# A change to a kernel

A Trainium2 kernel in raw Bass. Each change is traced through the code before it is run; then its result is given, and at the end why.

## The inputs

From the reference program:

~~~python
D_MODEL = 1024
BATCH = 1
SEQ = 1024
DEPTH = 1
CHUNK = 64
Q_BLOCK = 128
HEAD_DIM = 64
N_HEADS_A = 8
N_HEADS_B = 8
IDX_HEADS = 8
IDX_DIM = 64
TOPK_MAX = 256
ROPE_DIM = HEAD_DIM // 4
ROPE_THETA = 500000.0
N_GROUPS = 4
EXPERTS_PER_GROUP = 8
N_EXPERTS = N_GROUPS * EXPERTS_PER_GROUP
TOPK_IN_GROUP = 2
D_EXPERT = 512
EXPERT_BLOCK = 128
RMS_EPS = 1e-6
NEG_INF = -1e30
ATTN_SCALE = HEAD_DIM ** -0.5
IDX_SCALE = IDX_DIM ** -0.5
W_IN_SPLITS = (N_HEADS_A * HEAD_DIM, HEAD_DIM, HEAD_DIM, IDX_HEADS * IDX_DIM, IDX_DIM, IDX_HEADS,
               N_HEADS_B * HEAD_DIM, N_HEADS_B * HEAD_DIM, N_HEADS_B * HEAD_DIM, N_HEADS_B,
               D_MODEL, D_MODEL)
W_IN_COLS = sum(W_IN_SPLITS)
kernel_name = 'hybrid_dsa_fox_hiermoe_adaln_block'
_drawn_inputs = setup_inputs
def setup_inputs(seed: int = 0) -> dict:
    key = jax.random.key(seed)
    ks = jax.random.split(key, 24)
    L, D = DEPTH, D_MODEL
    def nrm(k, shape, scale):
        return jax.random.normal(k, shape, jnp.float32) * scale
    x = nrm(ks[0], (BATCH, SEQ, D), 1.0)
    c = nrm(ks[1], (BATCH, D), 1.0)
    start = jax.random.randint(ks[2], (BATCH, 1), 0, 64, dtype=jnp.int32) * CHUNK
    positions = (start + jnp.arange(SEQ, dtype=jnp.int32)[None, :]).astype(jnp.int32)
    return {
        'x': x,
        'c': c,
        'positions': positions,
        'w_mod': nrm(ks[3], (L, D, 6 * D), D ** -0.5),
        'b_mod': nrm(ks[4], (L, 6 * D), 0.02),
        'g_mix': 1.0 + nrm(ks[5], (L, D), 0.02),
        'w_in': nrm(ks[6], (L, D, W_IN_COLS), D ** -0.5),
        'b_forget': 2.0 + nrm(ks[7], (L, N_HEADS_B), 0.5),
        'w_out_a': nrm(ks[8], (L, N_HEADS_A * HEAD_DIM, D), (N_HEADS_A * HEAD_DIM) ** -0.5),
        'w_out_b': nrm(ks[9], (L, N_HEADS_B * HEAD_DIM, D), (N_HEADS_B * HEAD_DIM) ** -0.5),
        'w_out': nrm(ks[10], (L, D, D), D ** -0.5),
        'g_ffn': 1.0 + nrm(ks[11], (L, D), 0.02),
        'w_group': nrm(ks[12], (L, D, N_GROUPS), D ** -0.5),
        'b_group': nrm(ks[13], (L, N_GROUPS), 0.01),
        'w_router': nrm(ks[14], (L, D, N_EXPERTS), D ** -0.5),
        'b_router': nrm(ks[15], (L, N_EXPERTS), 0.01),
        'w_e_gate': nrm(ks[16], (L, N_EXPERTS, D, D_EXPERT), D ** -0.5),
        'w_e_up': nrm(ks[17], (L, N_EXPERTS, D, D_EXPERT), D ** -0.5),
        'w_e_down': nrm(ks[18], (L, N_EXPERTS, D_EXPERT, D), D_EXPERT ** -0.5),
        'g_final': 1.0 + nrm(ks[19], (D,), 0.02),
    }
def setup_inputs(seed=0):
    import zlib
    import numpy as np
    out = dict(_drawn_inputs(seed))
    spreads = {}
    factors = {'b_group': 6.754, 'b_router': 4.293, 'g_final': 2.839}
    for name, (base, spread) in spreads.items():
        noise = np.random.default_rng([zlib.crc32(name.encode()), seed]).standard_normal(out[name].shape)
        drawn = base * np.exp(spread * noise) if base else spread * noise
        out[name] = __import__('jax').numpy.asarray(drawn.astype(out[name].dtype))
    for name, factor in factors.items():
        out[name] = (out[name] * factor).astype(out[name].dtype)
    return out
~~~

## The kernel

This version passes the check below. Parts that the changes do not touch are left out, as marked.

~~~python
from contextlib import ExitStack
import numpy as np
import concourse.bass as bass
from concourse import mybir
F32 = mybir.dt.float32
F32R = mybir.dt.float32r
BF16 = mybir.dt.bfloat16
F16 = mybir.dt.float16
I32 = mybir.dt.int32
ALU = mybir.AluOpType
ACT = mybir.ActivationFunctionType
AX = mybir.AxisListType
ds = bass.ds
P = 128
D = 1024
S = 1024
KT = D // P
TT = S // P
HD = 64
NH = 8
PAIRS = NH // 2
ROPE = HD // 4
# ... lines 23 to 45 left out
U = 1024
# ... lines 47 to 57 left out
N_B, N_U = PAIRS * TT, 2 * PAIRS * TT
TILES = [b for _, _, b in UNITS[N_B:N_B + TT]]
LEAD = 3
# ... lines 61 to 67 left out
MOD_AT = N_B - TT
A2_AT = N_B + TT + 4
N_G = NT * KT
SPLIT_AT = {N_B + 14 + j: ("o", j) for j in range(6)}
SPLIT_AT.update({N_B + 20 + j: ("h", (2, 3, 0, 1)[j]) for j in range(4)})
SPLIT_AT[N_U - TT + 2] = ("o", 6)
SPLIT_LAST = {N_U - 3: (4,), N_U - 2: (5, 6), N_U - 1: (7,)}
# ... lines 75 to 81 left out
def key_groups(n):
    b = UNITS[n][2]
    return [range(k, min(k + 2, b + 1)) for k in range(0, b + 1, 2)]
GROUP_AT = [0]
TURN_AT = [0]
for _n in range(N_U):
    GROUP_AT.append(GROUP_AT[-1] + len(key_groups(_n)))
    TURN_AT.append(TURN_AT[-1] + len(key_groups(_n)) + (N_B - TT < _n <= N_B))
def qa_turn_at(i):
    return TURN_AT[N_B - TT + 2 + i] - 1
FIRST_OF_THREE = N_B + 1
def turn_bank(k):
    k -= TURN_AT[FIRST_OF_THREE]
    return (7, 4 + TURN_AT[FIRST_OF_THREE] % 2, 5 - TURN_AT[FIRST_OF_THREE] % 2)[k % 3] if k >= 0 else 4 + (k + TURN_AT[FIRST_OF_THREE]) % 2
def copied_before(k):
    since = k - TURN_AT[FIRST_OF_THREE]
# ... lines 98 to 113 left out
def build(nc, x, c, positions, w_mod, b_mod, g_mix, w_in, b_forget, w_out_a, w_out_b, w_out, g_ffn,
# ... lines 115 to 123 left out
    with ExitStack() as ctx:
# ... lines 125 to 141 left out
        ps = ctx.enter_context(nc.psum_tensor("ps", [P, 8, 512], F32))
# ... lines 143 to 174 left out
        va = at(20.5, 512, [TT, HD])
        relu = [at(30, U), at(31, U)]
        qtm = [at(32, 512, [NH, HD]), at(32.5, 512, [NH, HD])]
# ... lines 178 to 207 left out
        oT = [[at(u, U) for u in us] for us in o_at]
# ... lines 209 to 212 left out
        atm = [at(41 + z / 2, 512, [NH, HD]) for z in range(2)]
# ... lines 214 to 368 left out
        pt_copied = sem("pt_copied")
        pv_done = sem("pv_done")
        o_done = sem("o_done")
        wqa_in = sem("wqa_in")
        qa_ps = sem("qa_ps")
        qa_tm = sem("qa_tm")
        qa_rope = sem("qa_rope")
        qa_half = sem("qa_half")
        c_in = sem("c_in")
        x_in = [sem(f"x_in{t}") for t in range(TT)]
        mod_in = [sem(f"mod_in{k}") for k in range(4)]
        wi_in = [sem(f"wi_in{k}") for k in range(2)]
        stand = sem("stand")
        consts = sem("consts")
        freq_ok = sem("freq_ok")
        pool_chain = sem("pool_chain")
        dve_chain = sem("dve_chain")
        silu_e = sem("silu_e")
        sil_ok = sem("sil_ok")
        p_in = sem("p_in")
        mrow_ps = sem("mrow_ps")
        mrow_ok = sem("mrow_ok")
        ssq_ok = sem("ssq_ok")
        ms_ok = sem("ms_ok")
        sqrt_ok = sem("sqrt_ok")
        xn_ok = sem("xn_ok")
        acc_ok = sem("acc_ok")
        modp_ok = sem("modp_ok")
        mod1_ok = sem("mod1_ok")
        xt_ps = sem("xt_ps")
        xt_act = sem("xt_act")
        xt_dve = sem("xt_dve")
        ang_ok = sem("ang_ok")
        sin_ok = sem("sin_ok")
        ip_ps = sem("ip_ps")
        q_copied = sem("q_copied")
        k_spread = sem("k_spread")
        rope_ok = sem("rope_ok")
        it_ps = sem("it_ps")
        it_copied = sem("it_copied")
        f_ready = sem("f_ready")
        f_exp = sem("f_exp")
        f_ln = sem("f_ln")
        f_pre = sem("f_pre")
        cum_ps = sem("cum_ps")
        cum_sb = sem("cum_sb")
        cumt_ps = sem("cumt_ps")
        cumt_sb = sem("cumt_sb")
        cum_out = sem("cum_out")
        rel_ps = sem("rel_ps")
        relu_ok = sem("relu_ok")
        score_ok = sem("score_ok")
# ... lines 421 to 426 stand in the diff
        @block.sync
        def _(sp):
            sp.dma_start(rows_c[0:KT, :], c.rearrange("o (t p) -> (o t) p", p=P)).then_inc(c_in, 16)
            for t in range(TT):
                sp.dma_start(xs[:, t, :], x_v[t]).then_inc(x_in[t], 16)
            sp.dma_start(rows_bg[0:16, :], b_mod[0, 0:2 * D].rearrange("(t p) -> t p", p=P)).then_inc(p_in, 16)
            sp.dma_start(rows_bg[16:24, :], g_mix[0].rearrange("(t p) -> t p", p=P)).then_inc(p_in, 16)
            sp.dma_start(rows_p[0:TT, :], positions[0].rearrange("(t p) -> t p", p=P)).then_inc(p_in, 16)
            sp.dma_start(bfb, b_forget[0:1, :].to_broadcast([P, NH])).then_inc(p_in, 16)
            for k in range(4):
                sp.dma_start(mod1[k], w_mod_v[:, k % 2 * 4:k % 2 * 4 + 4, k // 2 * D:(k // 2 + 1) * D]).then_inc(mod_in[k], 16)
            for k in range(2):
                kts = slice(4 * k, 4 * k + 4)
                sp.dma_start(wcat[:, kts, 0:W_F], w_in_v[:, kts, C_KA:C_KA + W_F]).then_inc(wi_in[k], 16)
            sp.dma_start(wcat[:, :, W_F:W_N], w_in_v[:, :, C_F:C_F + NH], allow_slow_non_contiguous=True).then_inc(bmb_in, 16)
            sp.dma_start(wB[0], w_in_v[:, :, C_QB:C_QB + P]).then_inc(wb_in[0], 16)
            sp.wait_ge(xt_ps, 16)
            sp.wait_ge(modp_ok, 1)
            for n in range(4, 12):
                if n == 6:
                    sp.wait_ge(consts, 4)
                    sp.dma_start(at(45, 4 * U)[0:1, :], b_mod[0:1, 2 * D:6 * D]).then_inc(c_in, 16)
                if n >= 6:
                    sp.wait_ge(acc_ok, n - 3)
                sp.dma_start(mod2[n % 2], w_mod_v[:, :, n * 512:(n + 1) * 512]).then_inc(mod_in[n % 2], 16)
            for j in range(1, 3):
                if j == 1:
                    sp.wait_ge(ip_ps, TT)
                else:
                    sp.wait_ge(acc_ok, 10)
                sp.dma_start(wB[j], w_in_v[:, :, (C_QB, C_KB, C_VB)[j]:(C_QB, C_KB, C_VB)[j] + P]).then_inc(wb_in[j], 16)
            for kt in range(0, KT, 2):
                sp.dma_start((at(8, 3 * U, [6, 512]) if kt < 6 else at(50, U, [2, 512]))[:, kt % 6:kt % 6 + 2, :],
                             w_in_v[:, kt:kt + 2, C_QA:C_QA + 512]).then_inc(wqa_in, 16)
            sp.wait_ge(cumt_sb, 1)
            sp.dma_start(cum_d, cumT[0:NH, :]).then_inc(cum_out, 16)
            sp.wait_ge(cum_out, 16)
            def bias_rows(p):
                for z in range(2):
                    sp.dma_start(bias[p % 2][z], cum_d[2 * p + z:2 * p + z + 1, :].to_broadcast([P, S])).then_inc(row_in[p % 2], 16)
            def weights_b(p, j):
                col = (C_QB, C_KB, C_VB)[j] + p * P
                sp.dma_start(wB[j], w_in_v[:, :, col:col + P]).then_inc(wb_in[j], 16)
            sp.wait_ge(rel_ps, N_IU)
            bias_rows(0)
            bias_rows(1)
            for p in range(PAIRS - 1):
                for j in range(2):
                    sp.wait_ge(pj_ps, 6 * p + 2 * j + 2)
                    weights_b(p + 1, j)
                if p >= 1:
                    sp.wait_ge(lg_done, 2 * TT * p)
# ... lines 479 to 481 left out
            sp.wait_ge(lg_done, 2 * (N_B + TT))
# ... lines 483 to 557 left out
        def _(pool):
# ... lines 559 to 579 left out
            for t in range(TT):
# ... lines 581 to 583 left out
                for j, col in enumerate((P_KI, P_KA)):
                    for z in range(2):
                        chain.up(pool.tensor_copy(ktm[t % 2][:, j, z * HD + ROPE:(z + 1) * HD],
                                                  kraw[t % 2][:, col + ROPE:col + HD]))
                chain.up(pool.tensor_copy(va[:, t, :], kraw[t % 2][:, P_VA:P_VA + HD]))
# ... lines 589 to 595 left out
            for n in range(N_B):
# ... lines 597 to 659 left out
        def _(act):
# ... lines 661 to 667 left out
            def turned_x(t):
                act.wait_ge(xt_ps, 2 * t + 1)
                act.activation(hT[:, 0:4, t * P:(t + 1) * P], ps[:, 2 * t % 6, :].rearrange("p (j m) -> p j m", j=4), ACT.Copy).then_inc(xt_act, 1)
# ... lines 671 to 679 left out
            for i, bank in enumerate((6, 4)):
                act.wait_ge(mrow_ps, i + 3)
                act.activation(mrow[i][0:1, :], ps[0:1, bank, :], ACT.Copy).then_inc(mrow_ok, 1)
# ... lines 683 to 690 left out
            def project_out(t):
# ... lines 692 to 698 left out
                act.activation(kraw[t % 2][:, P_KI:P_KA], second[:, W_KI - 512:W_N - 512], ACT.Copy).then_inc(q_copied, 1)
                act.activation(kraw[t % 2][:, P_KA:P_N], first[:, W_KA:W_QI], ACT.Copy).then_inc(q_copied, 1)
                act.activation(q_rows[:, 0:512 - W_QI], first[:, W_QI:512], ACT.Copy).then_inc(q_copied, 1)
                act.activation(q_rows[:, 512 - W_QI:512], second[:, 0:W_KI - 512], ACT.Copy).then_inc(q_copied, 1)
            def turned_out(t):
                act.wait_ge(it_ps, t + 1)
                act.activation(qiT[:, :, t * P:(t + 1) * P], ps[:, 4 + t % 2, :].rearrange("p (j m) -> p j m", j=4),
                               ACT.Copy).then_inc(it_copied, 1)
                act.activation(kT[:, :, t * P:(t + 1) * P], ps[:, 6 + t % 2, 0:2 * P].rearrange("p (j m) -> p j m", j=2),
                               ACT.Copy).then_inc(it_copied, 1)
# ... lines 709 to 717 left out
            def positive(n):
# ... lines 719 to 723 left out
                act.activation(relu[n % 2][:, 0:w], ps[:, b:b + 2, :].rearrange("p a b -> p (a b)")[:, 0:w], ACT.Relu,
                               scale=float(HD ** -0.5)).then_inc(relu_ok, 1)
            def pj_evac(p, g):
# ... lines 727 to 734 left out
                bank = FIRST_BANK[g] if p == 0 and g < 4 else 7
                act.activation(dst, ps[:, bank, :], ACT.Copy, scale=float(HD ** -0.5) if j == 1 else 1.0).then_inc(pj_out, 1)
            def exps(n):
                b = UNITS[n][2]
                for z in range(2):
                    buf, u = logits(n)[z][:, 0:WB[b]], 2 * (n % TT) + z
                    act.wait_ge(lg_done, 2 * n + z + 1)
                    act.activation(buf, buf, ACT.Exp, bias=nmax[:, u:u + 1], scale=-1.0, accum_out=rs[:, u:u + 1]).then_inc(p_done, 1)
            def scaled(n, z):
                b = UNITS[n][2]
                buf, u = logits(n)[z][:, 0:WB[b]], 2 * (n % TT) + z
                act.wait_ge(r_ok, n + 1)
                act.activation(buf, buf, ACT.Copy, scale=rinv[:, u:u + 1]).then_inc(n_done, 1)
            def turned(n, f):
                g, k, keys = GROUP_AT[n] + f, TURN_AT[n] + f, key_groups(n)[f]
                act.wait_ge(t_done, k + 1)
                if g >= 4:
                    act.wait_ge(pv_done, g - 3)
                act.activation(pT_of(n, g)[:, 0:2 * len(keys) * P], ps[:, turn_bank(k), 0:2 * len(keys) * P], ACT.Copy).then_inc(pt_copied, 1)
            def broadcast(n):
                act.wait_ge(mbc_ps, n + 1)
                act.activation(acc[2 + n // 2][:, n % 2 * 512:n % 2 * 512 + 512], ps[:, 7, :], ACT.Copy).then_inc(mbc_ok, 1)
            def qa_copy(i):
                act.wait_ge(qa_ps, i + 1)
                if i >= 2:
                    act.wait_ge(t_done, qa_turn_at(i - 2) + 1)
                act.activation(atm[i % 2].rearrange("p h d -> p (h d)"), ps[:, 7, :], ACT.Copy).then_inc(qa_tm, 1)
            def qa_turned(i):
                k, t = qa_turn_at(i), TILES[i]
                act.wait_ge(t_done, k + 1)
                turned_q = ps[:, 4 + k % 2, :].rearrange("p (j m) -> p j m", j=4)
                act.activation(qaT[0][:, :, t * P:(t + 1) * P], turned_q[:, 0:2], ACT.Copy).then_inc(qa_half, 1)
                act.activation(qaT[1][:, :, t * P:(t + 1) * P], turned_q[:, 2:4], ACT.Copy).then_inc(pt_copied, 1)
            def high_o(j, half):
                g, kt = O_ORDER[j]
                if half == 0:
                    act.wait_ge(lg_done, 2 * (N_B + TT))
                    act.wait_ge(o_done, N_B if g == 1 else N_B + (kt + 1) * TT)
                act.activation(o_hi[g][kt], oT[g][kt][:, half * 512:half * 512 + 512], ACT.Copy).then_inc(hhi_ok, 1)
            def high(kt, half):
                if half == 0:
                    act.wait_ge(lg_done, 2 * (N_B + 2 * TT) if kt < 4 else 2 * N_U)
                act.activation(h_hi[half][kt], hT[:, kt, half * 512:half * 512 + 512], ACT.Copy).then_inc(hhi_ok, 1)
            def high_w(u, g):
                act.wait_ge(wo_in[u % 2], 64 * (u // 2) + 64)
                act.activation(w_hi[u % 2][g], w_raw[u % 2][g], ACT.Copy).then_inc(whi_ok, 1)
            for n in range(N_IU):
                positive(n)
                for g in range(4):
                    if n == 2 * PIECE_AFTER[KT * g + KT - 1] + 1 + (g > 0):
                        pj_evac(0, g)
            for n in range(-LEAD, N_U):
# ... lines 787 to 799 stand in the diff
                    scaled(n + LEAD - 1, z)
                if N_B - TT < n <= N_B:
                    qa_turned(n - (N_B - TT) - 1)
                if n + LEAD < N_U:
                    exps(n + LEAD)
                if -3 <= n < -1:
                    pj_evac(0, n + 7)
                elif 0 <= n < N_B - TT and n % TT in PJ_AT:
                    pj_evac(n // TT + 1, PJ_AT[n % TT])
                elif N_B - TT <= n < N_B:
                    qa_copy(n - (N_B - TT))
                if n in SPLIT_AT:
                    kind, j = SPLIT_AT[n]
                    if kind == "o":
                        high_o(j, 0)
                    else:
                        high(j, 0)
                for kt in SPLIT_LAST.get(n, ()):
                    high(kt, 0)
                if n >= N_U - 2:
                    act.wait_ge(t_done, TURN_AT[N_U - 3])
                    high_w(0, n - (N_U - 2))
            act.wait_ge(t_done, TURN_AT[N_U])
            high_o(7, 0)
            high_w(0, 2)
            def high_out(kt, n):
                act.wait_ge(wout_in[2 * n + kt // 4], 16)
                act.activation(wout_hi[n][kt], wout[:, kt, n * 512:(n + 1) * 512], ACT.Copy).then_inc(hhi_ok, 1)
            def high_m(t):
                act.wait_ge(mg_done, 2 + (t // 4 + 1) * KT)
                for h in range(2):
                    act.activation(m_hi[t][h], mT[:, 4 * h:4 * h + 4, t * P:(t + 1) * P], ACT.Copy).then_inc(hhi_ok, 1)
            for u in range(N_G):
                if u == KT:
                    act.wait_ge(yab_ps, KT)
                    for j in range(KT):
                        high_o(j, 1)
                if u + 1 < N_G:
                    for g in range(3):
                        high_w(u + 1, g)
                if 2 <= u < 6:
                    for kt in (2 * u - 4, 2 * u - 3):
                        high(kt, 1)
                if KT + 3 <= u < KT + 7:
                    for kt in (2 * (u - KT - 3), 2 * (u - KT - 3) + 1):
                        high_out(kt, 0)
                if u == N_G - 1:
                    act.wait_ge(yab_ps, N_G - 1)
                    high_m(0)
                    high_m(1)
                act.wait_ge(g_ps, u + 1)
                act.wait_ge(mg_done, u + 1)
# ... lines 852 to 858 left out
            for t in range(TT + 1):
# ... lines 860 to 869 left out
                if t >= 1:
                    u = t - 1
                    for h in range(2):
# ... lines 873 to 875 left out
                        act.activation(h2T[u % 2][h], ps[:, 4 + h, :], ACT.Copy).then_inc(h2t_ok, 1)
# ... lines 877 to 882 left out
            def xt_copy(b):
                act.wait_ge(rows_ps, b + 1)
                act.activation(xT.rearrange("q a n -> q (a n)"), ps[:, 0, 0:DQ], ACT.Copy).then_inc(xt_c, 1)
# ... lines 886 to 888 left out
            def hid_turned(b):
                act.wait_ge(ht_ps, b + 1)
                act.activation(hidT.rearrange("q a n -> q (a n)"), ps[:, 4, 0:FQ], ACT.Copy).then_inc(ht_ok, 1)
            def row_copy(q, n):
                act.wait_ge(xg_in[q], n)
                act.activation(xrow, xg[q], ACT.Copy).then_inc(xg_ok, 1)
# ... lines 895 to 919 left out
        def _(pe):
# ... lines 921 to 987 left out
            def index_scores(n):
# ... lines 989 to 992 left out
                for a in range(0, w, 512):
                    e = min(a + 512, w)
                    for z in range(2):
                        half = slice(z * HD, (z + 1) * HD)
# ... lines 997 to 1020 left out
                    pe.matmul(ps[:, 6, 0:TT * NH], ones[:], fx.rearrange("p a b -> p (a b)"), start=False, stop=True).then_inc(cum_ps, 1)
                if k == 3:
                    pe.wait_ge(cum_sb, 1)
                    pe.wait_ge(pj_out, 1)
                    for t in range(TT):
                        m = pe.transpose(ps[0:NH, 6 + t // 4, (t % 4) * P:(t % 4 + 1) * P], cum[:, t, :], ident[:])
                    m.then_inc(cumt_ps, 1)
            def pj_group(p, g):
                j, half = g // 2, g % 2
                if g % 2 == 0:
                    pe.wait_ge(wb_in[j], 16 * (p + 1))
                pe.wait_ge(pj_out, 6 * p + g)
                if j < 2:
                    for kt in range(KT):
                        m = pe.matmul(ps[:, 7, :], wB[j][:, kt, :], hT[:, kt, half * 512:(half + 1) * 512],
                                      start=kt == 0, stop=kt == KT - 1)
                else:
                    for a in range(4):
                        t = 4 * half + a
                        for kt in range(KT):
                            m = pe.matmul(ps[:, 7, a * P:(a + 1) * P], hT[:, kt, t * P:(t + 1) * P], wB[2][:, kt, :],
                                          start=kt == 0, stop=kt == KT - 1)
                m.then_inc(pj_ps, 1)
            def scores(n):
                kind, p, b = UNITS[n]
                if kind == "b":
                    q, k = raw[p % 2]
                    if n % TT == 0:
                        pe.wait_ge(pj_out, 6 * p + 4)
                else:
                    q, k = qaT[p // 2][:, p % 2, :], kT[:, 1, :]
                    if n < N_B + TT:
                        pe.wait_ge(pt_copied, qa_turn_at(n - N_B) + 1)
                pe.wait_ge(lg_done, 2 * n)
                for a in range(0, WB[b], 512):
                    e = min(a + 512, WB[b])
                    for z in range(2):
                        half = slice(z * HD, (z + 1) * HD)
                        m = pe.matmul(ps[:, 2 * z + a // 512, 0:e - a], q[half, b * P:(b + 1) * P], k[half, a:e], start=True, stop=True)
                m.then_inc(qk_done, 1)
            def turn_p(n, f):
                k, keys = TURN_AT[n] + f, key_groups(n)[f]
                if f == 0:
                    pe.wait_ge(n_done, 2 * n + 2)
                if k >= 2:
                    pe.wait_ge(pt_copied, copied_before(k))
                for i, kb in enumerate(keys):
                    for z in range(2):
                        m = pe.transpose(ps[:, turn_bank(k), (2 * i + z) * P:(2 * i + z + 1) * P], logits(n)[z][:, kb * P:(kb + 1) * P], ident[:])
                m.then_inc(t_done, 1)
            def values(n, f):
                kind, p, b = UNITS[n]
# ... lines 1073 to 1085 stand in the diff
            def qa_tile(i):
                t = TILES[i]
                if i == 0:
                    pe.wait_ge(wqa_in, 64)
                pe.wait_ge(mbc_ok, i + 1)
                for kt in range(KT):
                    m = pe.matmul(ps[:, 7, :], hT[:, kt, t * P:(t + 1) * P], wqa[kt], start=kt == 0, stop=kt == KT - 1)
                m.then_inc(qa_ps, 1)
            def qa_turn(i):
                k = qa_turn_at(i)
                pe.wait_ge(qa_rope, i + 1)
                pe.wait_ge(pt_copied, k - 1)
                for j in range(4):
                    m = pe.transpose(ps[:, 4 + k % 2, j * P:(j + 1) * P], atm[i % 2].rearrange("p h d -> p (h d)")[:, j * P:(j + 1) * P], ident[:])
                m.then_inc(t_done, 1)
            def modulate(n):
                if n == 0:
                    pe.wait_ge(acc_ok, 10)
                    pe.wait_ge(pj_out, 6 * PAIRS)
# ... lines 1105 to 1142 stand in the diff
                pe.matmul(out, w_h, a_h, start=first, stop=False)
                pe.matmul(out, w_h, a_l, start=False, stop=False)
                return pe.matmul(out, w_l, a_h, start=False, stop=last)
            for half in range(2):
                with pe.Fori(0, KT // 2) as i:
                    for slot in range(2):
                        done = 2 * i + slot + half * KT
                        pe.wait_ge(mg_done, done + 1)
                        pe.wait_ge(hlo_ok, SPLIT_DONE * half + (SPLIT_DONE - 1 if half == 0 else KT))
                        for g in range(2):
                            pe.wait_ge(wlo_ok, 3 * done + g + 1)
                            for kt in range(KT):
                                rows = slice(kt * P, (kt + 1) * P)
                                m = three_products(ps[:, 4 * slot + g, :], w_hi[slot][g][:, rows], w_lo[slot][g][:, rows],
                                                   h_hi[half][kt], h_lo[half][kt], kt == 0, kt == KT - 1)
                        m.then_inc(g_ps, 1)
                        pe.wait_ge(wlo_ok, 3 * done + 3)
                        pe.wait_ge(hlo_ok, SPLIT_DONE * (half + 1))
                        for g in range(2):
                            for kt in range(4):
                                rows = slice(g * 512 + kt * P, g * 512 + (kt + 1) * P)
                                m = three_products(ps[:, 4 * slot + 2 + g, :], w_hi[slot][2][:, rows], w_lo[slot][2][:, rows],
                                                   o_hi[g][kt], o_lo[half][g][kt], kt == 0, kt == 3)
                        m.then_inc(yab_ps, 1)
            def h2_turned(u):
                for h in range(2):
                    pe.wait_ge(h2_ok, 2 * u + h + 1)
                    if u >= 1:
                        pe.wait_ge(h2t_ok, 2 * u - 1 + h)
                    for j in range(4):
                        kt = 4 * h + j
                        m = pe.transpose(ps[:, 4 + h, j * P:(j + 1) * P], h2[u % 2][:, kt * P:(kt + 1) * P], ident[:])
                    m.then_inc(h2t_ps, 1)
            def router_logits(u):
                if u == 0:
                    pe.wait_ge(r_in, 64)
                if u >= 2:
                    pe.wait_ge(lg_ok, u - 1)
                for kt in range(KT):
                    if kt % 4 == 0:
                        pe.wait_ge(h2t_ok, 2 * u + kt // 4 + 1)
                    m = pe.matmul(ps[:, 6 + u % 2, 0:NG + NE], h2T[u % 2][kt // 4][:, kt % 4 * P:(kt % 4 + 1) * P], wgr[:, kt, :], start=kt == 0, stop=kt == KT - 1)
                m.then_inc(lg_ps, 1)
            for t in range(TT + 2):
                for r, n in Y_GROUPS.get(t, ()):
                    if (r, n) == (0, 0):
                        pe.wait_ge(g_exp, N_G - 1)
                    if (r, n) == (1, 0):
                        pe.wait_ge(mg_done, 2 + N_G - 1)
                    if r >= 2:
                        pe.wait_ge(yt_ok, 2 * (r - 2) + n + 1)
                    pe.wait_ge(hlo_ok, max(WOUT_DONE[n], M_DONE[r]))
# ... lines 1195 to 1298 left out
        def _(dve):
# ... lines 1300 to 1384 left out
            for t in range(TT):
# ... lines 1386 to 1400 left out
                for z in range(2):
                    o = z * HD
# ... lines 1403 to 1461 left out
                for b in range(NSB):
                    chain.up(dve.tensor_scalar(scb[b], scb[b], sigma[:, b:b + 1], None, ALU.mult))
                chain.up(dve.memset(thr_bits.bitcast(I32), 0))
                link(dve.memset(bitt.bitcast(I32), 1 << 30))
            def bit_set():
                link(dve.tensor_tensor(cand.bitcast(I32), thr_bits.bitcast(I32), bitt.bitcast(I32).to_broadcast([P, NSB]), ALU.bitwise_or))
                chain.up(dve.tensor_scalar(bitt.bitcast(I32), bitt.bitcast(I32), 1, None, ALU.logical_shift_right))
            def bit_count(b):
                count_block(ALU.is_ge, lambda b: cand[:, b:b + 1], b)
            def bit_keep():
                dve.wait_ge(dve_chain, chain.now())
                link(dve.tensor_tensor(cnt.bitcast(I32), cnt, kneed, ALU.is_ge))
                link(dve.copy_predicated(thr_bits, cnt.bitcast(I32), cand))
            search = [bit_set] + [lambda b=b: bit_count(b) for b in range(NSB)] + [bit_keep]
            cost = ([2] + [B0 + b + 3 for b in range(NSB)] + [4]) * BITS
            room = {n: 5 + UNITS[n][2] / 2 + 8 * (n % TT in PJ_AT or n >= N_B - TT) - UNITS[n + LEAD][2] / 3 if n >= 0 else 13 for n in SEARCH_STEPS}
            parts, k, at_cost, at_room = {}, 0, 0, 0
            for n in SEARCH_STEPS:
                at_room += room[n]
                while k < len(cost) and (at_cost + cost[k] / 2) * sum(room.values()) <= at_room * sum(cost):
                    at_cost += cost[k]
                    parts.setdefault(n, []).append(search[k % len(search)])
                    k += 1
            assert k == len(cost)
            root = float(HD ** -0.5)
            def largest(n):
                kind, p, b = UNITS[n]
                w = WB[b]
                dve.wait_ge(qk_done, n + 1)
                if n >= 4:
                    dve.wait_ge(t_done, TURN_AT[n - 2 if n == N_B + 1 else n - 3])
                for z in range(2):
                    u = 2 * (n % TT) + z
                    if kind == "b":
                        added = bias[p % 2][z][:, 0:w]
                        dve.wait_ge(mask_ok, 2 * n + z + 1)
                    else:
                        added = sc[:, MOFF[b]:MOFF[b] + w]
                    dve.tensor_tensor_reduce(logits(n)[z][:, 0:w], ps[:, 2 * z:2 * z + 2, :].rearrange("p a n -> p (a n)")[:, 0:w],
                                             added, -1.0 if kind == "b" else -root, 3e38, ALU.add, ALU.min,
                                             nmax[:, u:u + 1]).then_inc(lg_done, 1)
            def inverse(n):
                u = 2 * (n % TT)
                dve.wait_ge(p_done, 2 * n + 2)
                dve.reciprocal(rinv[:, u:u + 2], rs[:, u:u + 2]).then_inc(r_ok, 1)
            def scaled(n):
                b = UNITS[n][2]
                dve.wait_ge(r_ok, n + 1)
                for z in range(2):
                    buf, u = logits(n)[z][:, 0:WB[b]], 2 * (n % TT) + z
                    dve.tensor_scalar(buf, buf, rinv[:, u:u + 1], None, ALU.mult).then_inc(n_done, 1)
# ... lines 1513 to 1519 stand in the diff
                for b in range(NSB):
                    chain.up(dve.tensor_scalar(scb[b], scb[b], sigma[:, b:b + 1], None, ALU.mult))
                dve.wait_ge(dve_chain, chain.now())
            def count_above():
                count(ALU.is_gt, lambda b: thr_bits[:, b:b + 1])
                link(dve.tensor_scalar(cnt, cnt, -1.0, float(TOPK), ALU.mult, ALU.add))
            def choose(b):
                w, thr = WB[B0 + b], thr_bits[:, b:b + 1]
                link(dve.tensor_scalar(eqt[:, 0:w], scb[b], thr, None, ALU.is_equal))
                link(dve.tensor_tensor_scan(pre[:, 0:w], eqt[:, 0:w], eqt[:, 0:w], 0.0, ALU.add, ALU.bypass))
                link(dve.scalar_tensor_tensor(selt[:, 0:w], pre[:, 0:w], cnt[:, b:b + 1], eqt[:, 0:w], ALU.is_le, ALU.mult))
                link(dve.scalar_tensor_tensor(selt[:, 0:w], scb[b], thr, selt[:, 0:w], ALU.is_gt, ALU.add))
                link(dve.tensor_scalar(scb[b], selt[:, 0:w], -1.0, -NEG, ALU.add, ALU.mult))
            def rope_a(i):
                t, at_q = TILES[i], atm[i % 2]
                dve.wait_ge(qa_tm, i + 1)
                tq = art[i % 2]
                q = at_q[:, :, 0:ROPE]
                cs = cos2[:, t].rearrange("p a b -> p (a b)").unsqueeze(1)
                sn = sin2[:, t].rearrange("p a b -> p (a b)").unsqueeze(1)
                chain.up(dve.tensor_tensor(tq[:, 0], q, cs.to_broadcast([P, NH, ROPE]), ALU.mult))
                link(dve.tensor_tensor(tq[:, 1], q, sn.to_broadcast([P, NH, ROPE]), ALU.mult))
                chain.up(dve.tensor_tensor(at_q[:, :, 0:HALF], tq[:, 0, :, 0:HALF], tq[:, 1, :, HALF:ROPE], ALU.add))
                dve.tensor_tensor(at_q[:, :, HALF:ROPE], tq[:, 0, :, HALF:ROPE], tq[:, 1, :, 0:HALF], ALU.add).then_inc(qa_rope, 1)
            parts[-LEAD] = [count_first, signs_out]
            parts.setdefault(27, []).extend([signs_back, count_above])
            for n, b in CHOOSE_AT.items():
                parts.setdefault(n, []).append(lambda b=b: choose(b - B0))
            def modulate_a2():
                dve.wait_ge(bmb_in, 32)
                dve.wait_ge(mbc_ok, 8)
                dve.scalar_tensor_tensor(a2, a2, 1.0, gffn, ALU.add, ALU.mult).then_inc(mbc_ok, 1)
            split = Tally(hlo_ok)
            def low_o(j, half):
                g, kt = O_ORDER[j]
                dve.wait_ge(hhi_ok, split.n + 1)
                split.up(dve.tensor_tensor(o_lo[half][g][kt], oT[g][kt][:, half * 512:half * 512 + 512], o_hi[g][kt].bitcast(F32), ALU.subtract))
            def low(kt, half):
                dve.wait_ge(hhi_ok, split.n + 1)
                split.up(dve.tensor_tensor(h_lo[half][kt], hT[:, kt, half * 512:half * 512 + 512], h_hi[half][kt].bitcast(F32), ALU.subtract))
            def low_w(u, g):
                dve.wait_ge(whi_ok, 3 * u + g + 1)
                dve.tensor_tensor(w_lo[u % 2][g], w_raw[u % 2][g], w_hi[u % 2][g].bitcast(F32), ALU.subtract).then_inc(wlo_ok, 1)
            parts.setdefault(A2_AT, []).append(modulate_a2)
            for n, (kind, j) in SPLIT_AT.items():
                parts.setdefault(n + 1, []).append(lambda kind=kind, j=j: low_o(j, 0) if kind == "o" else low(j, 0))
            for n in range(N_U - 2, N_U):
                for kt in SPLIT_LAST[n - 1]:
                    parts.setdefault(n, []).append(lambda kt=kt: low(kt, 0))
            parts.setdefault(N_U - 1, []).append(lambda: low_w(0, 0))
            for n in range(-LEAD, N_U):
                todo = parts.get(n, [])
                if N_B < n <= FIRST_OF_THREE:
                    out_a(n - 1)
                if N_B - TT < n <= N_B:
                    rope_a(n - (N_B - TT) - 1)
                if n + LEAD < N_U:
                    largest(n + LEAD)
                if n > FIRST_OF_THREE:
                    out_a(n - 1)
                if N_B <= n + LEAD - 1 < N_U:
                    inverse(n + LEAD - 1)
                    scaled(n + LEAD - 1)
                half = len(todo) // 2 if n + LEAD < N_B else 0
                for piece in todo[:half]:
                    piece()
                if n + LEAD < N_B:
                    inverse(n + LEAD)
                for piece in todo[half:]:
                    piece()
            out_a(N_U - 1)
            low(KT - 1, 0)
            low_w(0, 1)
            low_o(KT - 1, 0)
            low_w(0, 2)
            dve.wait_ge(dve_chain, chain.now())
            dve.sem_inc(mg_done, 2)
            def low_out(kt, n):
                dve.wait_ge(hhi_ok, split.n + 1)
                split.up(dve.tensor_tensor(wout_lo[n][kt], wout[:, kt, n * 512:(n + 1) * 512], wout_hi[n][kt].bitcast(F32), ALU.subtract))
            def low_m(t):
                rows = slice(t * P, (t + 1) * P)
                for h in range(2):
                    dve.wait_ge(hhi_ok, split.n + 1)
                    for j in range(4):
                        m = dve.tensor_tensor(m_lo[4 * h + j][:, rows], mT[:, 4 * h + j, rows], m_hi[t][h][:, j, :].bitcast(F32), ALU.subtract)
                    split.up(m)
            for u in range(N_G):
                if u == KT:
                    for j in range(KT):
                        low_o(j, 1)
                if u + 1 < N_G:
                    for g in range(3):
                        low_w(u + 1, g)
                if 2 <= u < 6:
                    for kt in (2 * u - 4, 2 * u - 3):
                        low(kt, 1)
                if KT + 3 <= u < KT + 7:
                    for kt in (2 * (u - KT - 3), 2 * (u - KT - 3) + 1):
                        low_out(kt, 0)
                if u == N_G - 1:
                    low_m(0)
                    low_m(1)
                e = eg[u % 2]
                dve.wait_ge(g_exp, u + 1)
                link(dve.tensor_scalar(e, e, 1.0, None, ALU.add))
                link(dve.reciprocal(e, e))
                dve.wait_ge(yab_ps, u + 1)
                for g in range(2):
                    chain.up(dve.tensor_tensor(e[:, g * 512:(g + 1) * 512], e[:, g * 512:(g + 1) * 512],
                                               ps[:, 4 * (u % 2) + 2 + g, :], ALU.mult))
                dve.wait_ge(dve_chain, chain.now())
                dve.tensor_tensor(mT[:, u % KT, u // KT * 512:u // KT * 512 + 512], e[:, 0:512], e[:, 512:1024], ALU.add).then_inc(mg_done, 1)
            for kt in range(KT):
                low_out(kt, 1)
# ... lines 1635 to 1827 left out
~~~

## The check

Each version is built for the chip and then run in the instruction-level simulator with its race detector on. The run must end, and the outputs must be finite and agree with the reference within bounds. A version can fail by a data race, a semaphore race, a deadlock, NaN or inf, wrong values, a read of memory that it has not written, or a refusal by the build. The simulator fills memory that was never written with NaN and refuses most reads of bytes that still belong to an earlier tile.

## Change 1, to the kernel above

~~~diff
--- before.py
+++ after.py
@@ -421,6 +421,8 @@
         N_IU = NSB * NH
         def logits(n):
             return (lg_b if n < N_B else lg_a)[n % 4]
+        def out_of(n):
+            return ps[:, 6, n % 2 * P:(n % 2 + 1) * P]
         def pT_of(n, g):
             return (pT_b if n < N_B else pT_a)[g % 4]
         block = ctx.enter_context(nc.Block())
@@ -787,13 +789,13 @@
                 if 1 <= n <= N_B:
                     _, p, b = UNITS[n - 1]
                     act.wait_ge(pv_done, GROUP_AT[n])
-                    act.activation(oT[1][p][:, b * P:(b + 1) * P], ps[:, 6, 0:P], ACT.Copy).then_inc(o_done, 1)
-                if MOD_AT <= n < MOD_AT + 8:
-                    broadcast(n - MOD_AT)
+                    act.activation(oT[1][p][:, b * P:(b + 1) * P], out_of(n - 1), ACT.Copy).then_inc(o_done, 1)
                 left = [0, 1] if 0 <= n + LEAD - 1 < N_B else []
                 if n >= 0:
                     for f in range(len(key_groups(n))):
                         turned(n, f)
+                        if f == min(1, len(key_groups(n)) - 1) and MOD_AT <= n < MOD_AT + 8:
+                            broadcast(n - MOD_AT)
                         if left:
                             scaled(n + LEAD - 1, left.pop(0))
                 for z in left:
@@ -1073,13 +1075,14 @@
                 g, k, keys = GROUP_AT[n] + f, TURN_AT[n] + f, key_groups(n)[f]
                 pe.wait_ge(pt_copied, k + 1)
                 if f == 0:
-                    pe.wait_ge(o_done, n)
+                    if n >= 2:
+                        pe.wait_ge(o_done, n - 1)
                     if kind == "b" and n % TT == 0:
                         pe.wait_ge(pj_out, 6 * p + 6)
                 for i, kb in enumerate(keys):
                     for z in range(2):
                         v = vall[p % 2][:, kb, z * HD:(z + 1) * HD] if kind == "b" else va[:, kb, :]
-                        m = pe.matmul(ps[z * HD:(z + 1) * HD, 6, 0:P], v, pT_of(n, g)[:, (2 * i + z) * P:(2 * i + z + 1) * P],
+                        m = pe.matmul(out_of(n)[z * HD:(z + 1) * HD, :], v, pT_of(n, g)[:, (2 * i + z) * P:(2 * i + z + 1) * P],
                                       start=kb == 0, stop=kb == b)
                 m.then_inc(pv_done, 1)
             pe.wait_ge(relu_ok, N_IU)
@@ -1105,38 +1108,27 @@
                 else:
                     pe.wait_ge(qa_tm, n)
                 pe.matmul(ps[:, 7, :], ones[:], acc[2 + n // 2][:, (n % 2) * 512:(n % 2 + 1) * 512], start=True, stop=True).then_inc(mbc_ps, 1)
-            for n in range(-LEAD, FIRST_OF_THREE):
-                scores(n + LEAD)
+            for n in range(-LEAD, N_U):
                 groups = len(key_groups(n)) if n >= 0 else 0
+                banks = 3 if n >= FIRST_OF_THREE else 2
+                for f in range(min(groups, banks)):
+                    turn_p(n, f)
+                if n + LEAD < N_U:
+                    scores(n + LEAD)
                 if MOD_AT <= n < MOD_AT + 8:
                     modulate(n - MOD_AT)
-                for f in range(groups):
+                for f in range(banks, groups):
                     turn_p(n, f)
-                    if f >= 1:
-                        values(n, f - 1)
-                if N_B - TT < n <= N_B:
-                    qa_turn(n - (N_B - TT) - 1)
                 if -3 <= n < -1:
                     pj_group(0, n + 7)
                 elif 0 <= n < N_B - TT and n % TT in PJ_AT:
                     pj_group(n // TT + 1, PJ_AT[n % TT])
                 elif N_B - TT <= n < N_B:
                     qa_tile(n - (N_B - TT))
-                if groups:
-                    values(n, groups - 1)
-            for n in range(FIRST_OF_THREE, N_U):
-                if n + LEAD < N_U:
-                    scores(n + LEAD)
-                if n > FIRST_OF_THREE:
-                    values(n - 1, len(key_groups(n - 1)) - 1)
-                groups = len(key_groups(n))
+                if N_B - TT < n <= N_B:
+                    qa_turn(n - (N_B - TT) - 1)
                 for f in range(groups):
-                    turn_p(n, f)
-                    if f >= 2:
-                        values(n, f - 2)
-                if groups >= 2:
-                    values(n, groups - 2)
-            values(N_U - 1, len(key_groups(N_U - 1)) - 1)
+                    values(n, f)
             pe.wait_ge(mbc_ok, 9)
             pe.wait_ge(o_done, N_U)
             def three_products(out, w_h, w_l, a_h, a_l, first, last):
@@ -1513,7 +1505,7 @@
             def out_a(n):
                 _, p, b = UNITS[n]
                 dve.wait_ge(pv_done, GROUP_AT[n + 1])
-                dve.tensor_copy(oT[0][p][:, b * P:(b + 1) * P], ps[:, 6, 0:P]).then_inc(o_done, 1)
+                dve.tensor_copy(oT[0][p][:, b * P:(b + 1) * P], out_of(n)).then_inc(o_done, 1)
             dve.wait_ge(win_ok, B0)
             def signs_back():
                 link(dve.tensor_tensor(thr_bits, thr_bits, sigma, ALU.mult))
~~~

### Trace

1. Hunks in order.
   - Hunk 1 adds `out_of(n)`: PSUM bank 6, columns `n % 2 * 128` to `+128`.
   - Hunk 2 (ACT): the output copy reads `out_of(n - 1)`. `broadcast` moves from before the `turned` calls to after `turned(n, min(1, groups-1))`. It touches bank 7, `mbc_ps`, `mbc_ok` and `acc`.
   - Hunk 3 (PE `values`): the wait `o_done >= n` becomes `o_done >= n - 1` for n >= 2, and the output is `out_of(n)`.
   - Hunk 4 (PE main loop): the order becomes the first 2 or 3 `turn_p`, `scores(n+3)`, `modulate`, the other `turn_p`, `pj_group`/`qa_tile`, `qa_turn`, then all `values(n, f)`.
   - Hunk 5 (DVE `out_a`): it reads `out_of(n)`.

2. Constants: `TT=8`, `PAIRS=4`, so `N_B=32`, `N_U=64`, `MOD_AT=24` and `FIRST_OF_THREE=33`. `key_groups` gives ceil((b+1)/2) groups, at most 4. Two 128-column fp32 slices take 1 KiB of the 2 KiB bank 6, and `out_of(n)[z*HD:(z+1)*HD, :]` starts at partition 0 or 64. The operands are legal.

3. Can the pT buffers deadlock now that every `values(n, ·)` follows every `turn_p(n, ·)`? `turned` waits `pv_done >= g - 3`. With f at most 3, g - 3 is at most `GROUP_AT[n]`, which is the count after unit n-1. Those values were issued in the previous PE iteration. Unit n's own values are never needed, so four buffers are exactly enough.

4. Can `turn_p` ahead of `scores` deadlock? `turn_p(n, 0)` waits `n_done >= 2n+2`.
   - For b units that is ACT `scaled(n)` in ACT iteration n-2. It needs `inverse(n)` in DVE iteration n-3 and `scores(n)` in PE iteration n-3, all earlier.
   - For a units, DVE `scaled(n)` runs in DVE iteration n-2, needing `exps(n)` in ACT iteration n-3, also earlier.
   - `scores(n+3)` waits `lg_done >= 2(n+3)`, supplied by `largest(n+2)` in DVE iteration n-1. That needs `scores(n+2)` and t_done through `TURN_AT[n-1]`.
   - No cycle appears.

5. Turn banks: the body of `copied_before` is left out, but the sequence of k is unchanged: turns of n in order, then `qa_turn` at n = 25..32. At most `banks` turns run before `scores`. A later one, such as f=2 with two banks, needs the copy of f=0, and ACT does `turned(n,0)` without waiting for `scores(n+3)`. Between those copies ACT does `scaled(n+2, 0)`, whose `r_ok` comes from DVE iteration n-1. This closes.

6. Broadcast trips.
   - At n=24, PE does `turn_p`, `scores(27)`, `modulate(0)` (acc_ok 10, pj_out 24), the remaining turns, then `qa_tile(0)`, which waits `mbc_ok >= 1`. ACT does `turned(24,0)`, possibly `turned(24,1)`, then `broadcast(0)`. Those turns precede `modulate` on PE, because at least two are issued first or the unit has only one. No cycle.
   - At n=31, `modulate(7)` waits `qa_tm >= 7`, from `qa_copy(6)` in ACT iteration 30. This protects bank 7 too.
   - `qa_tile(i)` waits for `broadcast(i)` before it overwrites bank 7.

7. `qa_turn` now follows `qa_tile`. At n=25, `qa_tile(1)` needs `broadcast(1)`, which ACT reaches before `qa_turned(0)`. Then `qa_turn(0)` needs `qa_rope >= 1`, from DVE iteration 25, where `rope_a(0)` precedes `largest(28)`. `qa_turned(0)` then copies, and `qa_copy(1)` goes to `atm[1]` while `qa_turn(0)` reads `atm[0]`. The last, `qa_turn(7)`, is at n=32. `scores(32)` at n=29 needs the copy of qa turn 0 from n=25, and `scores(39)` at n=36 needs that of n=32. When bank 7 starts as a turn bank at n=33, `qa_copy(7)` has finished, because `qa_turn(7)` waited for `qa_rope >= 8`, which follows `qa_tm`.

8. Bank 6 accumulation: `start=kb == 0` clears bits over the whole bank on the two quadrants written. Does it harm the other slice? Unit n-1's matmuls all precede unit n's on PE, and its group is finished. The Trainium skill's PSUM page says only bits are cleared, so the finished data stays. The z halves use different quadrants. Values are safe.

9. Bank 6 in the b phase: can ACT read `out_of(n-1)` while PE writes `out_of(n)`? The explicit wait now covers only unit n-2. `values(n, 0)` still has `pe.wait_ge(pt_copied, k + 1)` with k = `TURN_AT[n]`, met by ACT `turned(n, 0)`. For 1 <= n <= 32 ACT issues the copy of n-1 before that, and the ACT queue is strict FIFO. For n=10, copy 9, then `turned(10,0)`, then `values(10,0)`: ordered in effect, so the relaxed wait costs nothing here.

10. Bank 6 in the a phase: the reader is now DVE, `out_a(n-1)` in DVE iteration n, waiting `pv_done >= GROUP_AT[n]`. At n=33, `out_a(32)` reads bank 6 columns 0..127 on all 128 partitions, and `values(33, 0)` writes bank 6 columns 128..255. PE's waits before that write:
    - `n_done >= 68`: DVE `scaled(33)`, iteration 31;
    - `lg_done >= 72`, in `scores(36)`: `largest(35)`, iteration 32;
    - `pt_copied`: ACT `turned(33, 0)`, which waits on `t_done` and `pv_done` only;
    - `o_done >= 32`: met by units 0..31.

    None requires `out_a(32)`. The old `o_done >= 33` did.

11. Middle trip n=34: `out_a(33)` comes after `largest(37)`, which waits for `scores(37)`. PE issues `scores(37)` and then goes straight to the remaining turns and `values(34, 0)`, whose waits are `o_done >= 33` and ACT's copy. DVE spends that time in a wide `tensor_tensor_reduce` and then reads bank 6 columns 128..255, so overlap with the writes to columns 0..127 is natural. The last, n=63, has no `largest`; `out_a(62)` and `values(63, 0)` both follow `values(62)` with only `o_done >= 62` on the PE side. Still unordered.

12. Do the disjoint columns excuse it? The bytes differ, so the data of unit n-1 is overwritten only by unit n+1, which waits `o_done >= n`. The Trainium skill's PSUM page, however, says two engines on one bank × 32-partition quadrant collide even at disjoint columns, with wrong reads. Both accesses cover all four quadrants of bank 6. This is a bank conflict.

13. `o_done` is incremented by ACT up to 32, then by DVE. DVE's first increment needs `values(32)`, which follows ACT's `turned(32,0)` and so its copy of unit 31. The increments stay ordered. The final `pe.wait_ge(o_done, N_U)` remains.

14. Weighing: no deadlock and no value error is visible. The one fault is bank 6 split in two column halves while the wait is loosened by one unit. The b units are shielded by ACT's FIFO and `pt_copied`; the a units, from n=33 on, have nothing between DVE's read and PE's write. The forecast is a PSUM bank conflict. The remaining doubt is whether the detector judges by bank or by bytes.

Verdict before the run: it fails with a data race (chance of passing: 24 in 100).

### Result

The version failed with a data race.

~~~text
PsumBankConflict: PSUM bank conflict (core 0): DVE READ(ps) and the earlier PE WRITE(ps) both use PSUM bank 6, partitions 0-31, and nothing orders them: the earlier instruction is PE instruction #1576 and engine DVE is only synchronized with PE instructions through #1569.
Prior Instruction I-5318 :  PE Matmult wait:S[o_done]>=32 out=[dt.float32@ps_set+3200:[[4096, 64], [1, 128]]] in=[dt.float32@arena_set+36864:[[52224, 128], [1, 128]], dt.float32@arena_set+20992:[[52224, 128], [1, 64]]] start_tensor_calc=True stop_tensor_calc=True tile_size=(128, 64) tile_position=(0, 0) 
Current Instruction I-10130 : DVE TensorCopy wait:S[pv_done]>=84 out=[dt.float32@arena_set+26496:[[52224, 128], [1, 128]]] in=[dt.float32@ps_set+3072:[[4096, 128], [1, 128]]]  update:S[o_done]++1
~~~

## Trying a fix

Steps 10 to 12 found this. `pv_done>=84` at ps+3072 is `out_a(32)`; `o_done>=32` at ps+3200 is `values(33, 0)`, both in bank 6. The wait loosened to `n - 1` set it off; units above `N_B`, read by DVE, need `o_done >= n`.

~~~diff
--- before.py
+++ after.py
@@ -1077,5 +1077,5 @@
                 if f == 0:
                     if n >= 2:
-                        pe.wait_ge(o_done, n - 1)
+                        pe.wait_ge(o_done, n if n > N_B else n - 1)
                     if kind == "b" and n % TT == 0:
                         pe.wait_ge(pj_out, 6 * p + 6)
~~~

From unit 33 on, PE writes bank 6 only after `out_a(n - 1)`. That copy follows at most `largest(n + 3)`, whose `scores(n + 3)` PE issues before `values(n, 0)`, so no cycle appears. The b units stay ordered by ACT's queue and `pt_copied`. The new order of turns and values was not yet run past this point, and `copied_before` is not printed; a hidden fault there is the main risk. Chance of passing: 86 in 100.

The patched version passed the check.

The run confirms the cure in the check; it was not run on a chip. From unit 33 on, `values(n, 0)` waits for `out_a(n - 1)`. Given up is that overlap of DVE's read with PE's next writes. The looser wait stays for units 2 to 32, where ACT's queue and `pt_copied` already order the copy, so the column halves of `out_of` now allow no overlap. The reordered PE loop stays whole.

## Why change 1 failed

The deciding rule is in the message and in the Trainium skill's PSUM page: two engines on one bank × quadrant collide even at disjoint columns. `out_of(n)` separates the units by bytes only. Before the change, `pe.wait_ge(o_done, n)` ordered DVE's read before PE's write. A chip would be harmed whenever the two accesses overlap in time: `PSUM_COLLISION` and wrong data in the read. Overlap on a chip is not run.

The trace in hindsight. The forecast before the run was right. Step 10 decided it, listing the waits before `values(33, 0)` and finding none that needs `out_a(32)`; step 12 supplied the bank × quadrant rule. Step 14's doubt, "whether the detector judges by bank or by bytes", is settled: by bank. The patched version passed with the column halves and the new PE order kept, which bears out that the missing wait alone was the fault.

One slip, in step 4: "t_done through `TURN_AT[n-1]`" fails at n = 31, where `largest(33)` waits for `TURN_AT[31]`. Its last turn is `qa_turn(5)` in PE iteration 30, whose `rope_a(5)` precedes `largest(33)`, so the no-cycle result stands. Step 5 left the body of `copied_before` unread, as it said.

To carry over. When a PSUM buffer is doubled by splitting columns inside one bank and a reader's wait is loosened by one unit, check every phase for a remaining order between the reading engine and the matmuls by bank × quadrant; here ACT's order covered the b units while the DVE reader of the a units had none.
